# A change to a kernel

A Trainium2 kernel in Tile for eight cores. Each change is traced through the code before it is run; then its result is given, and at the end why.

## The inputs

From the reference program:

~~~python
D_MODEL = 1024
BATCH = 1
SEQ = 512
DEPTH = 2
N_MIXERS = 2
N_RET = (DEPTH + 1) // 2
N_LRU = DEPTH // 2
RET_HEADS = D_MODEL // 256
RET_DK = 256
RET_DV = 2 * RET_DK
RET_QK_W = RET_HEADS * RET_DK
RET_V_W = RET_HEADS * RET_DV
RET_CHUNK = 128
ROPE_BASE = 10000.0
LRU_WIDTH = 1536
LRU_BLOCK = 256
LRU_BLOCKS = LRU_WIDTH // LRU_BLOCK
LRU_CONV = 4
LRU_C = 8.0
D_FF = ((8 * D_MODEL // 3 + 255) // 256) * 256
NORM_EPS = 1e-6
kernel_name = "hybrid_retention_rglru_sandwich"
_drawn_inputs = setup_float32
def setup_float32(seed: int = 0) -> dict:
    key = jax.random.key(0)
    ks = jax.random.split(key, 16)
    f32 = jnp.float32
    def normal(k, shape, fan_in):
        return jax.random.normal(k, shape, f32) * (fan_in ** -0.5)
    x = jax.random.normal(ks[0], (BATCH, SEQ, D_MODEL), f32)
    ret_w_in = normal(ks[1], (N_RET, D_MODEL, 2 * RET_QK_W + 2 * RET_V_W), D_MODEL)
    ret_w_out = normal(ks[2], (N_RET, RET_V_W, D_MODEL), RET_V_W)
    lru_w_in = normal(ks[3], (N_LRU, D_MODEL, 2 * LRU_WIDTH), D_MODEL)
    lru_conv_w = normal(ks[4], (N_LRU, LRU_CONV, LRU_WIDTH), LRU_CONV)
    lru_conv_b = 0.01 * jax.random.normal(ks[5], (N_LRU, LRU_WIDTH), f32)
    lru_gate_w = normal(ks[6], (N_LRU, 2, LRU_BLOCKS, LRU_BLOCK, LRU_BLOCK), LRU_BLOCK)
    lru_gate_b = 0.01 * jax.random.normal(ks[7], (N_LRU, 2, LRU_BLOCKS, LRU_BLOCK), f32)
    a0 = jax.random.uniform(ks[8], (N_LRU, LRU_WIDTH), f32, minval=0.9, maxval=0.999)
    lru_a_param = jnp.log(a0) - jnp.log1p(-a0)
    lru_w_out = normal(ks[9], (N_LRU, LRU_WIDTH, D_MODEL), LRU_WIDTH)
    norm_g = 1.0 + 0.02 * jax.random.normal(ks[10], (DEPTH, 4, D_MODEL), f32)
    ffn_w_in = normal(ks[11], (DEPTH, D_MODEL, 2 * D_FF), D_MODEL)
    ffn_w_out = normal(ks[12], (DEPTH, D_FF, D_MODEL), D_FF)
    return {"x": x, "ret_w_in": ret_w_in, "ret_w_out": ret_w_out,
            "lru_w_in": lru_w_in, "lru_conv_w": lru_conv_w, "lru_conv_b": lru_conv_b,
            "lru_gate_w": lru_gate_w, "lru_gate_b": lru_gate_b, "lru_a_param": lru_a_param,
            "lru_w_out": lru_w_out, "norm_g": norm_g,
            "ffn_w_in": ffn_w_in, "ffn_w_out": ffn_w_out}
def setup_float32(seed=0):
    import zlib
    import numpy as np
    out = dict(_drawn_inputs(seed))
    spreads = {}
    factors = {'lru_gate_b': 22.854}
    for name, (base, spread) in spreads.items():
        noise = np.random.default_rng([zlib.crc32(name.encode()), seed]).standard_normal(out[name].shape)
        drawn = base * np.exp(spread * noise) if base else spread * noise
        out[name] = __import__('jax').numpy.asarray(drawn.astype(out[name].dtype))
    for name, factor in factors.items():
        out[name] = (out[name] * factor).astype(out[name].dtype)
    return out
def setup_inputs():
    return {k: jnp.asarray(v).astype(jnp.bfloat16) for k, v in setup_float32(0).items()}
~~~

## The kernel

This version passes the check below. Parts that the changes do not touch are left out, as marked.

~~~python
import math
import numpy as np
import ml_dtypes
import concourse.bass as bass
from concourse import mybir
from concourse.libnrt import PhysicalAddress, get_dma_mask_from_physical, logical_to_physical_core_id
BF = mybir.dt.bfloat16
F32 = mybir.dt.float32
ACT = mybir.ActivationFunctionType
ALU = mybir.AluOpType
EPS = 1e-6
D = 1024
# ... lines 13 to 21 left out
def p2p(tc, cc, plan):
    for arm in tc.SwitchCoreId([mybir.EngineType.Pool]):
        me = arm.logical % 8
        src = arm.pa.phys
        items = plan(me)
        legal = []
        for (r, dst, s, ne, sem) in items:
            pd = phys_of(arm, r)
            legal.append((pd, get_dma_mask_from_physical(src, pd) if pd != src else 0xFFFF))
        taken, masks = 0, [0] * len(items)
        for i in sorted(range(len(items)), key=lambda i: bin(legal[i][1]).count("1")):
            free = [e for e in range(16) if (legal[i][1] & ~taken) >> e & 1]
            if len(items) <= 4 and items[i][3] < 4:
                rot = (me % 4) * items[i][3] % len(free)
                free = free[rot:] + free[:rot]
            free = free[: items[i][3]]
            assert len(free) == items[i][3]
            masks[i] = sum(1 << e for e in free)
            taken |= masks[i]
        ts = []
        for i, (r, dst, s, ne, sem) in enumerate(items):
            pa = PhysicalAddress.from_phys(legal[i][0])
            ts.append(bass.RemoteDMATransfer(
                dma_engine_mask=masks[i], src=s,
                dst=bass.Dst(dst, rid=pa.rid, pnc=pa.pnc, write_sem=sem.sem)))
        if ts:
            cc.remote_dma_fused(ts)
# ... lines 49 to 51 left out
    S4 = np.zeros((128, 32), np.float32)
    Bq = np.zeros((128, 128), np.float32)
# ... lines 54 to 69 left out
        F, H, fo = (3 * f + 1) // 2, 1 + 3 * (f // 2), f % 2
# ... lines 71 to 80 left out
        for c, row in col.items():
# ... lines 82 to 108 left out
        self.ops, self.bufs = {}, bufs
        self.tiles = {k: [] for k in bufs}
    def op(self, name, eng, dur, fn=None, deps=(), alloc=()):
        assert name not in self.ops
        self.ops[name] = (eng, dur, fn, tuple(deps), tuple(alloc))
        return name
# ... lines 115 to 118 left out
    def run(self, free, fill=None):
# ... lines 120 to 160 left out
                prev = self.tiles["pout"][-2] if len(self.tiles["pout"]) >= 2 else ()
                reps = int(gap * 0.6 / 0.133)
                if reps and all(r in end for r in prev):
                    self.tiles["pout"].append(())
# ... lines 165 to 173 left out
def kernel(tc, ins, outs):
# ... lines 175 to 182 left out
    V, S, G = nc.vector, nc.scalar, nc.gpsimd
    last = {}
    def mm(*a, **k):
        i = nc.tensor.matmul(*a, **k)
        last["pe"] = i
        return i
    def dma(gate=False, **k):
        i = nc.sync.dma_start(**k)
        if gate and "pe" in last:
            tc.add_manual_dep(i.ins, last.get("gate", last["pe"]).ins.name,
                              mybir.DependencyInfo(mybir.DependencyClass.Sync, mybir.DependencyReason.DATA), reason="pace")
        return i
    def bc(ap, n, pos):
        sh = list(ap.shape)
        sh.insert(pos, n)
        return ap.unsqueeze(pos).to_broadcast(sh)
    with tc.sbuf_pool(name="wp", bufs=1) as wp, tc.sbuf_pool(name="sp", bufs=1) as sp, \
# ... lines 200 to 202 left out
        def big(shape=(128, 512), dt=F32):
            return pa_.tile(list(shape), dt, name="pbig", tag="pbig")
        def misc(shape, dt=F32):
            return pm_.tile(shape, dt, name="pmisc", tag="pmisc")
        def stat(shape):
            return pm_.tile(shape, F32, name="pstat", tag="pstat")
        fin = [sp.tile([128, 8, 256], BF, name=f"fin{c}") for c in range(2)]
# ... lines 210 to 250 left out
        wf = [None, None]
# ... lines 252 to 259 left out
        def ffn_tail(l):
            wi, _, wt = wf[l]
            G.tensor_copy(wt[:, :, 0:64], wi[:, :, 640:704])
            G.tensor_copy(wt[:, :, 64:128], wi[:, :, 1344:1408])
# ... lines 264 to 276 left out
        lru = {}
        def lru_pieces():
            wlru = wp.tile([128, 12 * 1024], BF, name="wlru", tag="W1")
            wu = wlru[:, 0:4096].rearrange("p (k c) -> p k c", k=8)
            wy = wlru[:, 4096:7168].rearrange("p (k c) -> p k c", k=8)
            wlo = wlru[:, 7168:10240].rearrange("p (k c) -> p k c", k=3)
            wgF = wlru[:, 10240:11264].rearrange("p (g k c) -> p g k c", g=2, k=2)
            wgH = wlru[:, 11264:11776].rearrange("p (g k c) -> p g k c", g=2, k=2)
# ... lines 285 to 287 left out
            lo = ins["lru_w_out"][0]
# ... lines 289 to 307 left out
        gpost = sp.tile([128, 256], BF, name="gpost")
# ... lines 309 to 316 left out
        def pump(gen, n=1):
            for _ in range(n):
                next(gen, None)
        kT_o = sp.tile([128, 2, 256], BF, name="kT_o")
        v_o = sp.tile([128, 2, 512], BF, name="v_o")
        rsb = [[sp.tile([128, D], BF, name=f"rs{b}{c}") for c in range(2)] for b in range(2)]
        hTa = [[sp.tile([128, 4, 8, 32], BF, name=f"hTa{b}{c}") for c in range(2)] for b in range(2)]
        halo = [sp.tile([128, 8, 3], BF, name=f"halo{c}") for c in range(2)]
        cin = [sp.tile([128, 3], F32, name=f"cin{c}") for c in range(2)]
        dummy = [sp.tile([128, 6], BF, name=f"dummy{c}") for c in range(2)]
        onesD = sp.tile([128, 128], BF, name="onesD")
# ... lines 328 to 332 left out
        c16 = sp.tile([128, 1], F32, name="c16")
        G.memset(c16[:], 1.0)
        epsc = sp.tile([128, 1], F32, name="epsc")
# ... lines 336 to 339 left out
        ident = tabA[:, 0:128]
        S4 = tabA[:, 128:160]
# ... lines 342 to 344 left out
        Bq = tabC[:, 514:642]
        Lm = tabB[:, 768:1280].rearrange("p (q c) -> p q c", q=4)
        def rsqrt(src, n, name):
            y = tp.tile([128, n], F32, name=f"ny{n}", bufs=4)
            S.activation(y[:], src, ACT.Ln, bias=epsc[:])
            S.activation(y[:], y[:], ACT.Exp, scale=-0.5)
            return y
        with tc.collective(replica_groups=[list(range(8))], shared_outs=[t[:] for t in shared], sems=24) as cc:
            sems = list(cc.sems)
            new_sem = lambda: sems.pop(0)
            W0 = chain(ffn_in_pieces(0), ffn_out_pieces(0))
            W1 = chain(lru_pieces())
            hT0 = sp.tile([128, 8, 256], BF, name="hT0", tag="h0")
            gT = sp.tile([128, 64], F32, name="gT")
            rst = [None, None]
            nrst = [tp.tile([128, 1], F32, name="nrst") for c in range(2)]
            ss2 = tp.tile([128, 2], F32, name="ss")
            ss = [ss2[:, c:c + 1] for c in range(2)]
            def fill(n, w=None):
                w = big() if w is None else w
                for _ in range(n):
                    nc.tensor.matmul(w[:], onesD[:], wfill[:, 0:w.shape[1]], start=True, stop=True)
# ... lines 367 to 377 left out
            def xstat(c):
                junk = tp.tile([128, D], BF, name="junk", tag="part")
# ... lines 380 to 397 left out
            def proj_fm(w, nc_=1):
                ps = big((128, 2, 256))
# ... lines 400 to 418 left out
            for c in range(2):
                dg = tp.tile([128, 128], F32, name="dg", tag="hs")
# ... lines 421 to 429 left out
            s = new_sem()
            p2p(tc, cc, lambda me: [((me + 4) % 8, kT_o[:], kT[:], 8, s)])
            def proj_tm(w, c):
                ps = big()
# ... lines 434 to 437 left out
            for c in range(2):
                ps = proj_tm(wv, c)
                last["gate"] = S.activation(v[:, c, :], ps[:], ACT.Identity, scale=rst[c])
            s2 = new_sem()
# ... lines 442 to 449 left out
            def gproj(c):
                ps = proj_tm(wg, c)
# ... lines 452 to 458 left out
            cc.wait_inc(s, 8, acquire=[kT_o[:]], expected_ns=2500)
            P1 = sp.tile([128, 2, 256], BF, name="P1", tag="P1")
            P2 = sp.tile([128, 2, 128], BF, name="P2")
            srcs = [(kT, 0), (kT_o, 0), (kT, 1), (kT_o, 1)]
            for i in (0, 1, 2, 3):
                kt, c = srcs[i]
                n = 256 if i < 2 else 128
                ps = big((128, n))
                for m in range(2):
                    mm(ps[:], kt[:, m, 128 * c:128 * c + 128], qT[:, m, 256 - n:256], start=(m == 0), stop=(m == 1))
                dst = P1[:, i, :] if i < 2 else P2[:, i - 2, :]
                off = 256 * i if i < 2 else 512 + 128 * (i - 2)
                V.tensor_tensor(dst, ps[:], tabB[:, off:off + n], ALU.mult)
            cc.wait_inc(s2, 8, acquire=[v_o[:]], expected_ns=2500)
            def av(c, sgf=None):
# ... lines 474 to 482 left out
                st = tp.tile([128, 6], F32, name="bst")
# ... lines 484 to 496 left out
            def out_proj(lhs, w, nk, dst, klast=128, scale=None):
                pt = tp.tile([128, D], BF, name="part")
                for lo, n in ((0, 512), (512, 256), (768, 256)):
                    ps = po_.tile([128, n], F32, name="pout", tag="pout")
                    for k in range(nk):
                        kk = klast if k == nk - 1 else 128
                        mm(ps[:], lhs(k)[0:kk], w(k)[0:kk, lo:lo + n], start=(k == 0), stop=(k == nk - 1))
                    if lo == 512:
                        if scale is None:
                            V.tensor_copy(pt[:, lo:lo + n], ps[:])
                        else:
                            V.tensor_scalar(pt[:, lo:lo + n], ps[:], scale, None, ALU.mult)
                    elif scale is None:
                        last["rs"] = S.copy(pt[:, lo:lo + n], ps[:])
                    else:
                        last["rs"] = S.activation(pt[:, lo:lo + n], ps[:], ACT.Identity, scale=scale)
                    if lo == 0:
                        yield
                s = new_sem()
                p2p(tc, cc, lambda me: [((me // 4) * 4 + j, dst[32 * (me % 4):32 * (me % 4) + 32, :],
                                         pt[32 * j:32 * j + 32, :], 4, s) for j in range(4)])
                rs_sem.append(s)
                yield
            rs_sem = []
            def finish_attn(c, og, rr):
                pt = misc([128, 4, 128], BF)
                for i in range(4):
                    nc.tensor.transpose(pt[:, i, :], og[:, 128 * i:128 * i + 128], ident)
                ogT = tp.tile([128, 4, 128], BF, name="ogT", tag="xg")
# ... lines 526 to 613 stand in the diff
                V.tensor_scalar(hb[:], prm[:, 20:26], -1.0, None, ALU.mult)
                V.tensor_scalar(nsp[:], prm[:, 26:29], -1.0, 0.0, ALU.mult, ALU.max)
                V.tensor_tensor(nsp[:], nsp[:], ab[:], ALU.add)
                V.tensor_scalar(nsp[:], nsp[:], -8.0, None, ALU.mult)
            upre = [sp.tile([128, 4, 131], BF, name=f"upre{c}") for c in range(2)]
# ... lines 619 to 629 stand in the diff
                        mm(t["m"][:, k, :], rs[:, 128 * k:128 * k + 128], S4, start=True, stop=True)
                def sq():
                    t["sq"] = tp.tile([128, 8, 32], BF, name="sq")
                    S.activation(t["sq"][:], t["m"], ACT.Square)
                def mg():
                    t["mg"] = tp.tile([128, 8, 32], F32, name="mg")
                    V.tensor_tensor(t["mg"][:], t["m"], bc(gT[:, g1:g1 + 8], 32, 2), ALU.mult)
# ... lines 637 to 642 left out
                def ln():
                    t["r"] = tp.tile([128, 32], F32, name="ny32", bufs=4)
                    S.activation(t["r"][:], t["st"][:], ACT.Ln, bias=epsc[:])
                def ex():
                    S.activation(t["r"][:], t["r"][:], ACT.Exp, scale=-0.5)
                def mr():
                    V.tensor_tensor(t["mg"][:], t["mg"][:], bc(t["r"][:], 8, 1), ALU.mult)
                def xn():
                    x = sp.tile([128, 8, 32], F32, name=f"xn{b}{c}", tag=f"xn{b}{c}")
                    V.tensor_tensor(x[:], t["mg"][:], xres[c], ALU.add)
                    xres[c] = x[:]
                def sq2():
                    t["sq2"] = tp.tile([128, 8, 32], BF, name="sq2")
                    S.activation(t["sq2"][:], xres[c], ACT.Square)
                def xg():
                    t["xg"] = tp.tile([128, 8, 32], F32, name="xg")
                    V.tensor_tensor(t["xg"][:], xres[c], bc(gT[:, g2:g2 + 8], 32, 2), ALU.mult)
                def hs():
                    h = tp.tile([128, 8, 32], BF, name="hs")
                    last["gate"] = V.tensor_tensor(h[:], t["xg"][:], bc(t["r"][:], 8, 1), ALU.mult)
                    s = new_sem()
                    p2p(tc, cc, lambda me: [((me // 4) * 4 + j, dst[:, me % 4], h[:], 4, s) for j in range(4)])
                    ag_wait[c] = [(s, 16, dst)]
                    if with_halo:
                        hh = tp.tile([128, 8, 3], BF, name="hh")
                        V.tensor_copy(hh[:], h[:, :, 29:32])
                        sh = new_sem()
# ... lines 670 to 675 stand in the diff
                o(P + "mg", "DVE", 0.34, mg, [P + "sq"])
                o(P + "st", "PE", 0.2, stats("sq"), [P + "sq"], [("pstat", [P + "ln"])])
                o(P + "ln", "ACT", 0.17, ln, [P + "st"])
                o(P + "ex", "ACT", 0.12, ex, [P + "ln"])
                o(P + "mr", "DVE", 0.34, mr, [P + "mg", P + "ex"])
                o(P + "xn", "DVE", 0.34, xn, [P + "mr"])
                o(P + "sq2", "ACT", 0.31, sq2, [P + "xn"])
                o(P + "xg", "DVE", 0.34, xg, [P + "xn"])
                o(P + "st2", "PE", 0.2, stats("sq2"), [P + "sq2"], [("pstat", [P + "ln2"])])
# ... lines 685 to 692 stand in the diff
                        if i == 0:
                            t["pt"] = tp.tile([128, D], BF, name="part")
                        t[i] = po_.tile([128, n], F32, name="pout", tag="pout")
                        for k in range(nk):
                            kk = klast if k == nk - 1 else 128
                            mm(t[i][:], lhs(k)[0:kk], w(k)[0:kk, lo:lo + n], start=(k == 0), stop=(k == nk - 1))
                    return go
                def cps(i, lo, n, f):
                    def go():
                        ins_ = f(t["pt"][:, lo:lo + n], t[i][:])
                        if i == 2:
                            last["gate"] = ins_
                            s = new_sem()
# ... lines 706 to 726 stand in the diff
                h = tp.tile(lt3, F32, name=f"lh{c}", bufs=1)
                if c == 0:
                    y = tp.tile(lt3, F32, name="ly0", bufs=1)
                    er, ei = [tp.tile(lt3, F32, name="ez", tag="th") for g in range(2)]
                    swb, ib, ys = [tp.tile(lt3, BF, name=f"lb{i}", bufs=1) for i in range(3)]
                    er, ei, swb, ib, ys = er[:], ei[:], swb[:], ib[:], ys[:]
                else:
# ... lines 734 to 736 left out
                    ys1 = sp.tile(lt3, BF, name="ys1", tag="P1")
                    er, ei, swb, ib, ys = e2[:, 0], e2[:, 1], b2[:, 0], b2[:, 1], ys1[:]
                def u(hh):
                    def go():
                        if hh == 0:
                            gathered(c)
                        t["pu", hh] = big((128, 2, 128))
# ... lines 744 to 759 stand in the diff
                    else:
                        ht = tp.tile([128, 4, 3], F32, name="ht")
                        V.tensor_scalar(ht[:], upre[0][:, :, 128:131], m01[:, 1:2], None, ALU.mult)
                        V.scalar_tensor_tensor(up[:, :, 0:3], t["ph"][:], m01[:, 0:1], ht[:], ALU.mult, ALU.add)
                def conv(hh):
                    def go():
                        pc = t["pc", hh] = big((128, 2, 128))
                        for i in range(2):
                            ii = 2 * hh + i
                            for j in range(4):
                                mm(pc[:, i, :], dgc[:, 4 * ii + j, :], up[:, ii, j:j + 128], start=(j == 0), stop=False)
                            mm(pc[:, i, :], prow[:], bc(sel[:, 16 + ii], 128, 1), start=False, stop=True)
                    return go
                def ub(hh):
                    def go():
                        if "ub" not in t:
                            t["ub"] = tp.tile([128, 4, 128], BF, name="ub")
                        (S.copy if hh == 0 else V.tensor_copy)(t["ub"][:, 2 * hh:2 * hh + 2, :], t["pc", hh][:])
                    return go
                def gate(g):
                    def go():
                        pz = t["pz", g] = big((128, 3, 128))
                        for m in range(3):
# ... lines 783 to 791 stand in the diff
                    return lambda: S.activation(e, t["pz", g][:], ACT.Exp, scale=-1.0)
                def sg2(e):
                    return lambda: S.activation(e, e, ACT.Ln, bias=c16[:])
                def sg3(d_, e):
                    return lambda: S.activation(d_, e, ACT.Exp, scale=-1.0)
                def av_():
                    for m in range(3):
                        S.activation(a[:, m, :], er[:, m, :], ACT.Exp, scale=nsp[:, m:m + 1])
                def h1(m):
                    ini = 0.0 if c == 0 else carry["i"][:, m:m + 1]
                    return V.tensor_tensor_scan(h[:, m, :], a[:, m, :], swb[:, m, :], ini, ALU.mult, ALU.add)
                def he():
                    hend = tp.tile([128, 3], F32, name="hend")
# ... lines 805 to 815 stand in the diff
                    cc.wait_inc(t["s"], 8, acquire=[cin[c][:]], expected_ns=1400)
                    t["i2"] = tp.tile([128, 3], F32, name="i2")
                    if c == 0:
                        V.tensor_scalar(t["i2"][:], cin[c][:], m01[:, 1:2], None, ALU.mult)
                    else:
                        V.scalar_tensor_tensor(t["i2"][:], cin[c][:], m01[:, 0:1], carry["i"][:], ALU.mult, ALU.add)
# ... lines 822 to 832 left out
                    V.tensor_scalar(carry["i"][:], h[:, :, 127], m01[:, 1:2], None, ALU.mult)
                o = lambda n, *r, **k: Z.op(P + n, r[0], r[1], r[2], [P + d if d.startswith(".") is False else d[1:] for d in r[3]], **k)
                al = lambda *rd: [("pbig", [P + r for r in rd])]
                o("u0", "PE", 1.06, u(0), ["." + arrived], alloc=al("ua"))
                o("ua", "ACT", 0.27, lambda: S.copy(up[:, 0:2, 3:131], t["pu", 0][:]), ["u0"])
                o("hl", "PE", 0.85, hl, ["u0"], alloc=[("pout", [P + "hx"])])
# ... lines 839 to 846 stand in the diff
                o("r1", "ACT", 0.37, sg1(er, 0), ["zr"])
                o("r2", "ACT", 0.45, sg2(er), ["r1"])
                o("r3", "ACT", 0.42, sg3(er, er), ["r2"])
                o("a", "ACT", 0.88, av_, ["r3"])
                o("s1", "DVE", 0.47, lambda: V.scalar_tensor_tensor(er, a[:], 1.0 - 2.0 ** -24, a[:], ALU.min, ALU.mult), ["a"])
                o("s2", "ACT", 0.45, lambda: S.activation(er, er, ACT.Ln, scale=-1.0, bias=c16[:]), ["s1"])
                o("s3", "ACT", 0.42, lambda: S.activation(swb, er, ACT.Exp, scale=0.5), ["s2"])
# ... lines 854 to 867 left out
                o("y4", "ACT", 0.45, lambda: S.activation(y[:], y[:], ACT.Ln, bias=c16[:]), ["y3"])
                o("y5", "ACT", 0.42, lambda: S.activation(y[:], y[:], ACT.Exp, scale=-1.0), ["y4"])
                o("y6", "DVE", 0.47, lambda: V.tensor_tensor(ys, y[:], t["py"][:], ALU.mult), ["y5"])
                o("ci", "DVE", 0.13, ci, ["cin"])
                o("hy0", "DVE", 0.38, lambda: hy(0), ["ci"])
                o("hy1", "DVE", 0.6, lambda: hy(1), ["hy0", "y6"])
                o("hy2", "DVE", 0.8, lambda: hy(2), ["hy1"])
# ... lines 875 to 883 stand in the diff
                    def go():
                        if j == i == 0:
                            gathered(c)
                            t["act"] = tp.tile([128, 6, 128], BF, name="act")
                        n, m = len(tiles), tiles[i]
                        if i == 0:
                            t["g", j], t["u", j] = big((128, n, 128)), big((128, n, 128))
# ... lines 891 to 894 left out
                        t["dst", j] = t["act"][:, tiles[0]:tiles[0] + n, :]
                        t["shape", j] = [128, n, 128]
                    return go
                def tail():
# ... lines 899 to 903 left out
                def e1(j):
                    def go():
                        sh = t["shape", j]
                        e = tp.tile([128] + sh[1:], F32, name="eg", tag="E")
                        t["e", j] = e[0:sh[0]]
                        S.activation(t["e", j], t["gv", j], ACT.Exp, scale=-1.0)
                    return go
                names = []
                for j, tiles in enumerate(((0, 1), (2, 3), (4,), None)):
                    q = f"{P}{j}"
# ... lines 914 to 920 stand in the diff
                            Z.op(q + z, "PE", 1.06, mms(j, tiles, i), pre,
                                 [("pbig", [q + "e1", q + "m1"]), ("pbig", [q + "m2"])] if i == 0 else [])
                            pre = [q + z]
                    Z.op(q + "e1", "ACT", 0.12 + 0.08 * n, e1(j), [q + "g"], [("E", [q + "m2"])])
                    Z.op(q + "e2", "ACT", 0.2 + 0.08 * n, lambda j=j: S.activation(t["e", j], t["e", j], ACT.Ln, bias=c16[0:t["shape", j][0]]), [q + "e1"])
                    Z.op(q + "e3", "ACT", 0.12 + 0.1 * n, lambda j=j: S.activation(t["e", j], t["e", j], ACT.Exp, scale=-1.0), [q + "e2"])
# ... lines 927 to 978 stand in the diff
            sg1 = gproj(1)
            adv(A0)
            A1 = finish_attn(1, *av(1, sg1))
            adv(A0)
            adv(A0)
            after_rs(W0, 2)
# ... lines 985 to 991 left out
            xres = [xT[:, :, 0:32], xT[:, :, 32:64]]
# ... lines 993 to 995 left out
            S.copy(prm[:], pv[:])
            tapcol = lambda j, i: prm[:, 2 * j + i:2 * j + i + 1] if i < 2 else prm[:, 8 + 4 * (i - 2) + j:9 + 4 * (i - 2) + j]
            ab = sp.tile([128, 3], F32, name="ab")
            S.activation(ab[:], prm[:, 26:29], ACT.Abs)
            S.activation(ab[:], ab[:], ACT.Exp, scale=-1.0)
# ... lines 1001 to 1067 stand in the diff
~~~

## The check

Each version is built for the chip and then run in the instruction-level simulator with its race detector on. The run must end, and the outputs must be finite and agree with the reference within bounds. A version can fail by a data race, a semaphore race, a deadlock, NaN or inf, wrong values, a read of memory that it has not written, or a refusal by the build. The simulator fills memory that was never written with NaN and refuses most reads of bytes that still belong to an earlier tile. Tile gives a tile its slot at its first write; tiles of one tag take their slots in the order in which the code first writes them, while other ready work may be reordered; a deadlock over slots is found when the kernel is built.

## Change 1, to the kernel above

~~~diff
--- before.py
+++ after.py
@@ -526,88 +526,16 @@
                 V.tensor_copy(ogT[:], pt[:])
                 yield
                 yield from out_proj(lambda k: ogT[:, k, :], lambda k: wro[:, k, :], 4, rsb[0][c], scale=rr[:])
-            def post(b, c, g1, g2, dst, with_halo=False):
-                rs = rsb[b % 2][c]
-                cc.wait_inc(rs_sem.pop(0), 16, acquire=[rs[:]], expected_ns=2200)
-                ps = misc([128, 256])
-                pmv = ps[:].rearrange("p (k t) -> p k t", k=8)
-                for k in range(8):
-                    mm(pmv[:, k, :], rs[:, 128 * k:128 * k + 128], S4, start=True, stop=True)
-                sq = tp.tile([128, 8, 32], BF, name="sq")
-                S.activation(sq[:], pmv, ACT.Square)
-                mg = tp.tile([128, 8, 32], F32, name="mg")
-                V.tensor_tensor(mg[:], pmv, bc(gT[:, g1:g1 + 8], 32, 2), ALU.mult)
-                yield
-                st = stat([128, 64])
-                for k in range(8):
-                    mm(st[:, 0:32], onesD[:], sq[:, k, :], start=(k == 0), stop=(k == 7))
-                r = rsqrt(st[:, 0:32], 32, "p")
-                V.tensor_tensor(mg[:], mg[:], bc(r[:], 8, 1), ALU.mult)
-                xn = sp.tile([128, 8, 32], F32, name=f"xn{b}{c}", tag=f"xn{b}{c}")
-                V.tensor_tensor(xn[:], mg[:], xres[c], ALU.add)
-                xres[c] = xn[:]
-                sq2 = tp.tile([128, 8, 32], BF, name="sq2")
-                S.activation(sq2[:], xn[:], ACT.Square)
-                xg = tp.tile([128, 8, 32], F32, name="xg")
-                V.tensor_tensor(xg[:], xn[:], bc(gT[:, g2:g2 + 8], 32, 2), ALU.mult)
-                yield
-                for k in range(8):
-                    mm(st[:, 32:64], onesD[:], sq2[:, k, :], start=(k == 0), stop=(k == 7))
-                r2 = rsqrt(st[:, 32:64], 32, "p")
-                hs = tp.tile([128, 8, 32], BF, name="hs")
-                V.tensor_tensor(hs[:], xg[:], bc(r2[:], 8, 1), ALU.mult)
-                s = new_sem()
-                p2p(tc, cc, lambda me: [((me // 4) * 4 + j, dst[:, me % 4], hs[:], 4, s) for j in range(4)])
-                ag_wait[c] = [(s, 16, dst)]
-                if with_halo:
-                    hh = tp.tile([128, 8, 3], BF, name="hh")
-                    V.tensor_copy(hh[:], hs[:, :, 29:32])
-                    sh = new_sem()
-                    p2p(tc, cc, lambda me: [((1 - me // 4) * 4 + j, halo[c][:], hh[:], 2, sh) for j in range(4)]
-                        if me % 4 == 3 else [])
-                    ag_wait[c].append((sh, 2, halo[c]))
-                yield
             ag_wait = [None, None]
             def gathered(c):
                 s, n, t = ag_wait[c].pop(0)
                 cc.wait_inc(s, n, acquire=[t[:]], expected_ns=2200)
-            def silu_mul(dst, g, u, shape):
-                e = tp.tile([128] + shape[1:], F32, name="eg", tag="E")
-                ev = e[0:shape[0]]
-                S.activation(ev, g, ACT.Exp, scale=-1.0)
-                S.activation(ev, ev, ACT.Ln, bias=c16[0:shape[0]])
-                S.activation(ev, ev, ACT.Exp, scale=-1.0)
-                V.tensor_tensor(ev, ev, g, ALU.mult)
-                V.tensor_tensor(dst, u, ev, ALU.mult)
-            def ffn(l, c, hT, dst):
-                wi, wo, wt = wf[l]
-                gathered(c)
-                hv = lambda k: hT[:, :, k, :]
-                act = tp.tile([128, 6, 128], BF, name="act")
-                for tiles in ((0, 1), (2, 3), (4,)):
-                    n = len(tiles)
-                    pgt = big((128, n, 128))
-                    put = big((128, n, 128))
-                    for i, m in enumerate(tiles):
-                        for (d_, off) in ((pgt, 0), (put, 704)):
-                            for k in range(8):
-                                mm(d_[:, i, :], wi[:, k, off + 128 * m:off + 128 * m + 128], hv(k), start=(k == 0), stop=(k == 7))
-                        if i == n - 1:
-                            silu_mul(act[:, tiles[0]:tiles[0] + n, :], pgt[:], put[:], [128, n, 128])
-                        yield
-                ptl = big((128, 128))
-                for k in range(8):
-                    mm(ptl[:], wt[:, k, :], hv(k), start=(k == 0), stop=(k == 7))
-                silu_mul(act[0:64, 5, :], ptl[0:64, :], ptl[64:128, :], [64, 128])
-                yield
-                yield from out_proj(lambda k: act[:, k, :], wf[l][1], 6, dst, klast=64)
-            dgc = None
-            def conv_diags():
-                nonlocal dgc
-                dgc = sp.tile([128, 16, 128], BF, name="dgc", tag="dgc")
+            dgc = sp.tile([128, 16, 128], BF, name="dgc", tag="dgc")
+            def diag_ops(ready):
                 for i in range(4):
                     for j in range(4):
-                        G.tensor_scalar(dgc[:, 4 * i + j, :], ident, tapcol(j, i), None, ALU.mult)
+                        Z.op(f"dg{i}{j}", "POOL", 0.6,
+                             lambda i=i, j=j: G.tensor_scalar(dgc[:, 4 * i + j, :], ident, tapcol(j, i), None, ALU.mult), [ready])
             hb = sp.tile([128, 6], F32, name="hb")
             nsp = sp.tile([128, 3], F32, name="nsp")
             def lru_params():
@@ -619,11 +547,11 @@
             hend0 = sp.tile([128, 3], F32, name="hend0")
             zero = sp.tile([128, 1], F32, name="zero")
             G.memset(zero[:], 0.0)
-            def post_ops(P, b, c, g1, g2, dst, ready, take, with_halo=False):
+            def post_ops(P, b, c, g1, g2, dst, ready, src, with_halo=False, loads=None):
                 t = {}
                 rs = rsb[b % 2][c]
                 def w():
-                    cc.wait_inc(take(), 16, acquire=[rs[:]], expected_ns=1400)
+                    cc.wait_inc(rsd[src], 16, acquire=[rs[:]], expected_ns=1400)
                     ps = misc([128, 256])
                     t["m"] = ps[:].rearrange("p (k t) -> p k t", k=8)
                     for k in range(8):
@@ -670,6 +598,7 @@
                         p2p(tc, cc, lambda me: [((1 - me // 4) * 4 + j, halo[c][:], hh[:], 2, sh) for j in range(4)]
                             if me % 4 == 3 else [])
                         ag_wait[c].append((sh, 2, halo[c]))
+                    paced(loads)
                 o = Z.op
                 o(P + "w", "PE", 0.2, w, [ready], [("pmisc", [P + "sq", P + "mg"])])
                 o(P + "sq", "ACT", 0.27, sq, [P + "w"])
@@ -685,8 +614,12 @@
                 o(P + "ln2", "ACT", 0.17, ln, [P + "st2"])
                 o(P + "ex2", "ACT", 0.12, ex, [P + "ln2"])
                 o(P + "hs", "DVE", 0.42 if with_halo else 0.34, hs, [P + "xg", P + "ex2"])
-                o(P + "sent", None, 1.5, None, [P + "hs"])
-            def out_ops(P, lhs, w, nk, dst, deps, sent, klast=128):
+                o(P + "sent", None, 2.0, None, [P + "hs"])
+            def paced(loads):
+                if loads is not None:
+                    loads()
+                last.pop("gate", None)
+            def out_ops(P, lhs, w, nk, dst, deps, klast=128, loads=None):
                 t = {}
                 def mms(i, lo, n):
                     def go():
@@ -706,21 +639,19 @@
                             pt = t["pt"]
                             p2p(tc, cc, lambda me: [((me // 4) * 4 + j, dst[32 * (me % 4):32 * (me % 4) + 32, :],
                                                      pt[32 * j:32 * j + 32, :], 4, s) for j in range(4)])
-                            sent(s)
-                            pump(W2, 4)
-                            last.pop("gate")
+                            rsd[P] = s
+                            paced(loads)
                     return go
                 for i, (lo, n, eng, f) in enumerate(((0, 512, "ACT", S.copy), (512, 256, "DVE", V.tensor_copy),
                                                      (768, 256, "ACT", S.copy))):
                     Z.op(f"{P}o{i}", "PE", nk * n * 0.42e-3, mms(i, lo, n), deps if i == 0 else [f"{P}o{i - 1}"],
                          [("pout", [f"{P}p{i}"])])
-                    Z.op(f"{P}p{i}", eng, (0.48, 0.34, 0.27)[i], cps(i, lo, n, f), [f"{P}o{i}"])
-                Z.op(P + "rs", None, 1.5, None, [f"{P}p{i}" for i in range(3)])
+                    Z.op(f"{P}p{i}", eng, (0.48, 0.34, 0.27)[i], cps(i, lo, n, f), [f"{P}o{i}"] + ([f"{P}p0", f"{P}p1"] if i == 2 else []))
+                Z.op(P + "rs", None, 2.0, None, [f"{P}p{i}" for i in range(3)])
             lt3 = [128, 3, 128]
             carry = {}
-            def lru_ops(P, c, arrived):
+            def lru_ops(P, c, arrived, loads):
                 hT, dst, up = hTa[1][c], rsb[0][c], upre[c]
-                wu, wy, wgF, wgH = lru["wu"], lru["wy"], lru["wgF"], lru["wgH"]
                 hv = lambda k: hT[:, :, k, :]
                 t = {}
                 a = tp.tile(lt3, F32, name=f"la{c}", bufs=1)
@@ -744,16 +675,14 @@
                         for i in range(2):
                             for k in range(8):
                                 o = 256 * hh + 128 * i
-                                mm(t["pu", hh][:, i, :], wu[:, k, o:o + 128], hv(k), start=(k == 0), stop=(k == 7))
-                        if hh == 0 and c == 0:
-                            pump(W2, 7)
+                                mm(t["pu", hh][:, i, :], lru["wu"][:, k, o:o + 128], hv(k), start=(k == 0), stop=(k == 7))
                     return go
                 def hl():
                     gathered(c)
                     t["ph"] = po_.tile([128, 4, 3], F32, name="pout", tag="pout")
                     for i in range(4):
                         for k in range(8):
-                            mm(t["ph"][:, i, :], wu[:, k, 128 * i:128 * i + 128], halo[c][:, k, :], start=(k == 0), stop=(k == 7))
+                            mm(t["ph"][:, i, :], lru["wu"][:, k, 128 * i:128 * i + 128], halo[c][:, k, :], start=(k == 0), stop=(k == 7))
                 def hx():
                     if c == 0:
                         V.tensor_scalar(up[:, :, 0:3], t["ph"][:], m01[:, 1:2], None, ALU.mult)
@@ -783,9 +712,9 @@
                             mm(pz[:, m, :], prow[:], bc(sel[:, 20 + 3 * g + m], 128, 1), start=True, stop=False)
                             for k in range(2):
                                 if m < 2:
-                                    l, r = wgF[:, g, k, 128 * m:128 * m + 128], t["ub"][:, k, :]
+                                    l, r = lru["wgF"][:, g, k, 128 * m:128 * m + 128], t["ub"][:, k, :]
                                 else:
-                                    l, r = wgH[:, g, k, :], t["ub"][:, 2 + k, :]
+                                    l, r = lru["wgH"][:, g, k, :], t["ub"][:, 2 + k, :]
                                 mm(pz[:, m, :], l, r, start=False, stop=(k == 1))
                     return go
                 def sg1(e, g):
@@ -805,11 +734,12 @@
                     last["gate"] = V.tensor_copy(hend[:], h[:, :, 127])
                     s = t["s"] = new_sem()
                     p2p(tc, cc, lambda me: [((me + 4) % 8, cin[c][:], hend[:], 8, s)])
+                    last.pop("gate", None)
                 def ymm():
                     t["py"] = big((128, 3, 128))
                     for i in range(3):
                         for k in range(8):
-                            mm(t["py"][:, i, :], wy[:, k, 128 * i:128 * i + 128], hv(k), start=(k == 0), stop=(k == 7))
+                            mm(t["py"][:, i, :], lru["wy"][:, k, 128 * i:128 * i + 128], hv(k), start=(k == 0), stop=(k == 7))
                 def y2():
                     V.scalar_tensor_tensor(y[:], y[:], 1.0 / 0.044715, t["py"][:], ALU.add, ALU.mult)
                 def ci():
@@ -839,8 +769,8 @@
                 o("u1", "PE", 1.06, u(1), ["hl"], alloc=al("ud"))
                 o("ud", "DVE", 0.34, lambda: V.tensor_copy(up[:, 2:4, 3:131], t["pu", 1][:]), ["u1"])
                 o("hx", "DVE", 0.15 if c == 0 else 0.3, hx, ["hl"] if c == 0 else ["hl", ".R0.ud", ".R0.ua"])
-                o("c0", "PE", 0.66, conv(0), ["ua", "hx"], alloc=al("b0"))
-                o("c1", "PE", 0.66, conv(1), ["ud", "hx"], alloc=al("b1"))
+                o("c0", "PE", 0.66, conv(0), ["ua", "hx"] + [f".dg{i}{j}" for i in range(2) for j in range(4)], alloc=al("b0"))
+                o("c1", "PE", 0.66, conv(1), ["ud", "hx"] + [f".dg{i}{j}" for i in range(2, 4) for j in range(4)], alloc=al("b1"))
                 o("b0", "ACT", 0.27, ub(0), ["c0"])
                 o("b1", "DVE", 0.34, ub(1), ["c1"])
                 o("zr", "PE", 0.6, gate(0), ["b0", "b1"], alloc=al("r1"))
@@ -875,9 +805,9 @@
                 if c == 0:
                     o("cy", "DVE", 0.13, cy, ["hy2"])
                 out_ops(P, lambda k: t["hy"][:, k, :], lambda k: lru["wlo"][:, k, :], 3, dst, [P + "hy2"],
-                        lambda s: rsd.__setitem__(P, s))
+                        loads=loads)
             rsd = {}
-            def ffn_ops(P, l, c, hT, dst, arrived):
+            def ffn_ops(P, l, c, hT, dst, arrived, tail_op, loads=None):
                 hv = lambda k: hT[:, :, k, :]
                 t = {}
                 def mms(j, tiles, i):
@@ -914,7 +844,7 @@
                     n = len(tiles) if tiles else 1
                     pre = [arrived] if j == 0 else [f"{P}{j - 1}g"]
                     if tiles is None:
-                        Z.op(q + "g", "PE", 0.53, tail, pre + [P + "tail"], [("pbig", [q + "e1", q + "m1", q + "m2"])])
+                        Z.op(q + "g", "PE", 0.53, tail, pre + [tail_op], [("pbig", [q + "e1", q + "m1", q + "m2"])])
                     else:
                         for i in range(n):
                             z = "g" if i == n - 1 else "h"
@@ -927,52 +857,73 @@
                     Z.op(q + "m1", "DVE", 0.07 + 0.134 * n, lambda j=j: V.tensor_tensor(t["e", j], t["e", j], t["gv", j], ALU.mult), [q + "e3"])
                     Z.op(q + "m2", "DVE", 0.07 + 0.134 * n, lambda j=j: V.tensor_tensor(t["dst", j], t["uv", j], t["e", j], ALU.mult), [q + "m1"])
                     names.append(q + "m2")
-                out_ops(P, lambda k: t["act"][:, k, :], lambda k: wf[l][1](k), 6, dst, names, rs_sem.append, klast=64)
+                out_ops(P, lambda k: t["act"][:, k, :], lambda k: wf[l][1](k), 6, dst, names, klast=64, loads=loads)
             identF = sp.tile([128, 128], F32, name="identF")
             xq = [None, None]
-            def residual_tm(c):
-                pt = misc([128, 2, 128])
-                xv = xres[c].rearrange("p (q u) t -> p u q t", u=2)
-                tmp = tp.tile([128, 2, 4, 32], F32, name="xqt", tag="mg")
-                G.tensor_copy(tmp[:], xv)
-                for u in range(2):
-                    nc.tensor.transpose(pt[:, u, :], tmp[:, u].rearrange("p q t -> p (q t)"), identF[:])
-                t = sp.tile([128, 256], F32, name=f"xq{c}")
-                S.copy(t[:], pt[:].rearrange("p u d -> p (u d)"))
-                xq[c] = t
-            def last_post(c):
+            def resid_ops(P, c, ready, after=()):
+                t = {}
+                def a():
+                    t["t"] = tp.tile([128, 2, 4, 32], F32, name="xqt", bufs=1)
+                    G.tensor_copy(t["t"][:], xres[c].rearrange("p (q u) t -> p u q t", u=2))
+                def b():
+                    t["p"] = misc([128, 2, 128])
+                    for u in range(2):
+                        nc.tensor.transpose(t["p"][:, u, :], t["t"][:, u].rearrange("p q t -> p (q t)"), identF[:])
+                def e():
+                    xq[c] = sp.tile([128, 256], F32, name=f"xq{c}")
+                    S.copy(xq[c][:], t["p"][:].rearrange("p u d -> p (u d)"))
+                Z.op(P + "a", "POOL", 0.34, a, [ready] + list(after))
+                Z.op(P + "b", "PE", 0.45, b, [P + "a"], [("pmisc", [P + "e"])])
+                Z.op(P + "e", "ACT", 0.27, e, [P + "b"])
+            def last_ops(P, c, ready, src, resid):
+                t = {}
                 rs = rsb[1][c]
-                cc.wait_inc(rs_sem.pop(0), 16, acquire=[rs[:]], expected_ns=2200)
-                ps = misc([128, 256])
-                for q in range(4):
-                    mm(ps[:, 0:256], Lm[:, q, :], rs[:, 256 * q:256 * q + 256], start=(q == 0), stop=(q == 3))
-                junk = tp.tile([128, 256], BF, name="junk2")
-                sl = tp.tile([128, 1], F32, name="ss2")
-                S.activation(junk[:], ps[:, 0:256], ACT.Square, accum_out=sl[:])
-                t = tp.tile([128, 256], F32, name="pn")
-                V.tensor_tensor(t[:], ps[:, 0:256], gpost[:], ALU.mult)
-                yield
-                st = stat([128, 1])
-                mm(st[:], Bq, sl[:], start=True, stop=True)
-                r = rsqrt(st[:], 1, "l")
-                xo = tp.tile([128, 256], BF, name="xo")
-                V.scalar_tensor_tensor(xo[:], t[:], r[:], xq[c][:], ALU.mult, ALU.add)
-                slot = lambda me: me if c == 0 else (me + 4) % 8
-                z = slot(0)
-                s = new_sem()
-                p2p(tc, cc, lambda me: [] if me == 0 else [(0, fin[c][:, slot(me), :], xo[:], 2, s)]
-                    + [(me, dummy[c][:, 2 * i:2 * i + 2], xo[:, 0:2], n, s) for i, n in enumerate((8, 4, 2))])
-                V.tensor_copy(fin[c][:, z, :], xo[:])
-                yield
-                others = [fin[c][:, 1:8, :]] if c == 0 else [fin[c][:, 0:4, :], fin[c][:, 5:8, :]]
-                cc.wait_inc(s, 14, acquire=others + [dummy[c][:]], expected_ns=2500)
-                row = 256 * c
-                for q in range(4):
-                    eng = nc.sync if q % 2 == 0 or c == 0 else nc.scalar
-                    eng.dma_start(
-                        out=out[0, row:row + 256, 256 * q:256 * q + 256].rearrange("(r t) c -> t r c", t=32),
-                        in_=fin[c][32 * q:32 * q + 32, :, :])
-                yield
+                def w():
+                    cc.wait_inc(rsd[src], 16, acquire=[rs[:]], expected_ns=1400)
+                    t["p"] = misc([128, 256])
+                    for q in range(4):
+                        mm(t["p"][:], Lm[:, q, :], rs[:, 256 * q:256 * q + 256], start=(q == 0), stop=(q == 3))
+                def sq():
+                    junk = tp.tile([128, 256], BF, name="junk2")
+                    t["sl"] = tp.tile([128, 1], F32, name="ss2")
+                    S.activation(junk[:], t["p"][:], ACT.Square, accum_out=t["sl"][:])
+                def mg():
+                    t["t"] = tp.tile([128, 256], F32, name="pn")
+                    V.tensor_tensor(t["t"][:], t["p"][:], gpost[:], ALU.mult)
+                def st():
+                    t["st"] = stat([128, 1])
+                    mm(t["st"][:], Bq, t["sl"][:], start=True, stop=True)
+                def ln():
+                    t["r"] = tp.tile([128, 1], F32, name="nyl")
+                    S.activation(t["r"][:], t["st"][:], ACT.Ln, bias=epsc[:])
+                def ex():
+                    S.activation(t["r"][:], t["r"][:], ACT.Exp, scale=-0.5)
+                def xo():
+                    x = tp.tile([128, 256], BF, name="xo")
+                    V.scalar_tensor_tensor(x[:], t["t"][:], t["r"][:], xq[c][:], ALU.mult, ALU.add)
+                    slot = lambda me: me if c == 0 else (me + 4) % 8
+                    s = t["s"] = new_sem()
+                    p2p(tc, cc, lambda me: [] if me == 0 else [(0, fin[c][:, slot(me), :], x[:], 2, s)]
+                        + [(me, dummy[c][:, 2 * i:2 * i + 2], x[:, 0:2], n, s) for i, n in enumerate((8, 4, 2))])
+                    V.tensor_copy(fin[c][:, slot(0), :], x[:])
+                def dout():
+                    others = [fin[c][:, 1:8, :]] if c == 0 else [fin[c][:, 0:4, :], fin[c][:, 5:8, :]]
+                    cc.wait_inc(t["s"], 14, acquire=others + [dummy[c][:]], expected_ns=2500)
+                    row = 256 * c
+                    for q in range(4):
+                        eng = nc.sync if q % 2 == 0 or c == 0 else nc.scalar
+                        eng.dma_start(
+                            out=out[0, row:row + 256, 256 * q:256 * q + 256].rearrange("(r t) c -> t r c", t=32),
+                            in_=fin[c][32 * q:32 * q + 32, :, :])
+                o = Z.op
+                o(P + "w", "PE", 0.5, w, [ready], [("pmisc", [P + "sq", P + "mg"])])
+                o(P + "sq", "ACT", 0.37, sq, [P + "w"])
+                o(P + "mg", "DVE", 0.34, mg, [P + "sq"])
+                o(P + "st", "PE", 0.05, st, [P + "sq"], [("pstat", [P + "ln"])])
+                o(P + "ln", "ACT", 0.15, ln, [P + "st"])
+                o(P + "ex", "ACT", 0.1, ex, [P + "ln"])
+                o(P + "xo", "DVE", 0.6, xo, [P + "mg", P + "ex", resid + "e"])
+                o(P + "out", None, 4.0, dout, [P + "xo"])
             W2 = chain(ffn_in_pieces(1), ffn_out_pieces(1), gpost_pieces())
             adv = lambda g, n=1: [next(g, None) for _ in range(n)]
             A0 = finish_attn(0, *av(0, sg0))
@@ -1001,67 +952,28 @@
             S.activation(ab[:], ab[:], ACT.Ln, bias=c16[:])
             lru_params()
             G.tensor_copy(identF[:], ident)
+            rsd = {"A0.": rs_sem.pop(0), "A1.": rs_sem.pop(0)}
+            Z = Sched({"pbig": 4, "pout": 2, "pmisc": 1, "pstat": 1, "E": 2})
+            Z.op("arr0", None, 0.8)
+            Z.op("arr1", None, 2.5)
+            post_ops("P0.", 0, 0, 8, 16, hTa[0][0], "arr0", "A0.", loads=lambda: pump(W0, 4))
+            post_ops("P1.", 0, 1, 8, 16, hTa[0][1], "arr1", "A1.", loads=lambda: pump(W1, 8))
+            Z.op("E.tail", "POOL", 1.2, lambda: ffn_tail(0), ["P1.hs"])
+            diag_ops("P1.hs")
+            ffn_ops("E0.", 0, 0, hTa[0][0], rsb[1][0], "P0.sent", "E.tail", loads=lambda: (pump(W1, 2), pump(W2, 4)))
+            ffn_ops("E1.", 0, 1, hTa[0][1], rsb[1][1], "P1.sent", "E.tail", loads=lambda: pump(W2, 2))
+            post_ops("Q0.", 1, 0, 24, 32, hTa[1][0], "E0.rs", "E0.", True, loads=lambda: pump(W2, 2))
+            post_ops("Q1.", 1, 1, 24, 32, hTa[1][1], "E1.rs", "E1.", True)
+            lru_ops("R0.", 0, "Q0.sent", lambda: pump(W2, 4))
+            lru_ops("R1.", 1, "Q1.sent", lambda: pump(W2, 1))
+            post_ops("T0.", 2, 0, 40, 48, hTa[0][0], "R0.rs", "R0.")
+            post_ops("T1.", 2, 1, 40, 48, hTa[0][1], "R1.rs", "R1.")
+            resid_ops("X0.", 0, "T0.xn")
+            resid_ops("X1.", 1, "T1.xn", ["X0.b"])
+            Z.op("F.tail", "POOL", 1.2, lambda: ffn_tail(1), ["R0.rs"])
+            ffn_ops("F0.", 1, 0, hTa[0][0], rsb[1][0], "T0.sent", "F.tail")
+            ffn_ops("F1.", 1, 1, hTa[0][1], rsb[1][1], "T1.sent", "F.tail")
+            last_ops("U0.", 0, "F0.rs", "F0.", "X0.")
+            last_ops("U1.", 1, "F1.rs", "F1.", "X1.")
+            Z.run({"PE": 0.8, "ACT": 1.8, "DVE": 1.0}, lambda n: fill(n, po_.tile([128, 256], F32, name="pout", tag="pout")))
             order.__exit__(None, None, None)
-            P0, P1_ = post(0, 0, 8, 16, hTa[0][0]), post(0, 1, 8, 16, hTa[0][1])
-            adv(P0)
-            fill(3)
-            adv(P0)
-            fill(3)
-            adv(P0)
-            pump(W0, 4)
-            adv(P1_)
-            fill(3)
-            adv(P1_)
-            fill(4)
-            adv(P1_)
-            ffn_tail(0)
-            conv_diags()
-            F0 = ffn(0, 0, hTa[0][0], rsb[1][0])
-            F1 = ffn(0, 1, hTa[0][1], rsb[1][1])
-            for _ in range(8):
-                adv(F0)
-                pump(W1)
-            Q0 = post(1, 0, 24, 32, hTa[1][0], True)
-            adv(F1)
-            pump(W1)
-            adv(F1)
-            pump(W1)
-            adv(F1)
-            pump(W1)
-            adv(Q0)
-            adv(F1)
-            adv(Q0)
-            adv(F1, 2)
-            pump(W1)
-            adv(Q0)
-            adv(F1)
-            pump(W1, 8)
-            pump(W2, 1)
-            adv(F1)
-            Z = Sched({"pbig": 4, "pout": 2, "pmisc": 1, "pstat": 1, "E": 2})
-            with tc.manual_schedule(engines={mybir.EngineType.Activation, mybir.EngineType.DVE}):
-                Z.op("arr0", None, 0.0)
-                Z.op("arr1", None, 2.0)
-                post_ops("Q1.", 1, 1, 24, 32, hTa[1][1], "arr1", lambda: rs_sem.pop(0), True)
-                lru_ops("R0.", 0, "arr0")
-                lru_ops("R1.", 1, "Q1.sent")
-                post_ops("T0.", 2, 0, 40, 48, hTa[0][0], "R0.rs", lambda: rsd["R0."])
-                post_ops("T1.", 2, 1, 40, 48, hTa[0][1], "R1.rs", lambda: rsd["R1."])
-                Z.op("F0.tail", "POOL", 1.2, lambda: ffn_tail(1), ["R0.rs"])
-                ffn_ops("F0.", 1, 0, hTa[0][0], rsb[1][0], "T0.sent")
-                Z.op("rest", None, 11.0, None, ["T1.sent", "F0.o2"])
-                Z.run({"PE": 0.0, "ACT": 0.3, "DVE": 0.0}, lambda n: fill(n, po_.tile([128, 256], F32, name="pout", tag="pout")))
-            last.pop("gate", None)
-            F1 = ffn(1, 1, hTa[0][1], rsb[1][1])
-            U0, U1 = last_post(0), last_post(1)
-            adv(F1, 2)
-            residual_tm(0)
-            adv(F1)
-            adv(U0)
-            adv(F1)
-            adv(U0)
-            adv(F1, 3)
-            adv(U0)
-            residual_tm(1)
-            adv(F1)
-            adv(U1, 3)
~~~

### Trace

1. The hunks in order.
 - The old `post`, `silu_mul`, `ffn` and `conv_diags` go. `dgc` becomes an early `sp` tile and `diag_ops` writes it on Pool.
 - `post_ops` takes its semaphore from `rsd[src]` and gains `paced(loads)`.
 - `out_ops` stores `rsd[P]`, and `p2` now depends on `p0` and `p1`.
 - `lru_ops` reads `lru[...]` lazily, drops its `pump(W2, 7)`, and `c0`/`c1` name the `dg` ops.
 - `ffn_ops` takes `tail_op`.
 - `resid_ops` and `last_ops` replace `residual_tm` and the generator `last_post` (`pmisc`, `pstat`, `xqt`, `fin`, `dummy`).
 - The main part puts everything in one `Z` before `order.__exit__`.

2. Are the reduce-scatter semaphores matched with their waits? `rsd = {"A0.": rs_sem.pop(0), "A1.": rs_sem.pop(0)}`: Python evaluates left to right, and `out_proj` appended A0's semaphore, then A1's. The interleaving at A0/A1 is partly printed: `A1` is made after `adv(A0)`, and A0 is advanced further. `out_ops` then sets `rsd["E0."]` in the function of `E0.p2`. `Q0.w` depends on `E0.rs`, which depends on p0, p1 and p2, so the key exists. The same holds for R0→T0 and F0→U0. Each wait is for 16: four senders times four engines.

3. Does the semaphore supply hold? Two for kT and v, two for A, two for P, two for E, four for Q with halo, four for R (cin and out), two each for T, F and U make 22 on the printed lines, against `sems=24`. Each stream takes its own from `new_sem()`, which pops it from the list, so no wait can be met by another stream's increments.

4. Is `pt` complete when the transfer is issued? `p2p` reads `pt[32 * j:32 * j + 32, :]`, all 1024 columns. The added dependency makes `p2` come after p0 (columns 0–511) and p1 (512–767) in trace order, so Tile sees all three writers before the reader. This closes.

5. Are `dgc`'s bytes written before they are read? `conv(hh)` reads `dgc[:, 4 * ii + j, :]` with ii = 2·hh + i. For hh=0 that is 0–7, written by dg00..dg13; for hh=1 it is 8–15, written by dg20..dg33. The `c0` and `c1` lists name exactly these: ".dg00" loses its dot and becomes "dg00", the op's name. The lambda binds i and j by default arguments. `tapcol` and `prm` exist before `diag_ops("P1.hs")` is called. Operands are SBUF on Pool, as GpSimd needs.

6. Are the weights loaded in time? For W0, `P0.hs` pumps 4, the same count as the removed code after `P0`. E0 waits for `P0.sent`, and `E.tail` waits for `P1.hs`, with P0 starting earlier (0.8 against 2.5).
 For W2, the old count before `F0.tail` was 1 + 7 + 4 = 12. The new one is 4 (E0) + 2 (E1) + 2 (Q0) + 4 (R0) = 12 before F0, then 1 after R1, fitting a last `gpost` piece.
 For W1, the old calls before R0 could make 8 + 3 + 1 + 8 = 20 steps; the new ones make 8 + 2 = 10. Whether `lru_pieces` has more than ten pieces is on left-out lines, and the old surplus may only have drained an exhausted generator. The split of 8 and 2 fits a count chosen exactly, but does not prove it.

7. Do gated loads hang? `dma(gate=True)` depends on `last["gate"]`, set just before in `hs` or `p2`. `paced` runs the loads and then pops with a default. The gating instruction precedes the load and does not read it. In `he`, the gate is set and popped after `p2p`, so no stale gate is left. The W2 loads at E0 may wait for an older tile's release, but E1's matmuls need no later W2 load. No cycle shows.

8. Can slots deadlock when E0/E1, P0/P1 and F0/F1 interleave? `act` gets its slot at the first `m2`. With one slot, E1's first m2 would wait for E0's o2, and a PE order with E1's matmuls first could lock. But `nrst` makes two tiles of one name in `tp` without a `bufs` argument, both live, and `er, ei` are two `th` tiles, both live. So `tp` gives at least two slots. E0 and E1 take two; F0 needs E0's, long finished. `mg`, `xg`, `hs` and `part` hold at most a pair likewise. `ny32` has 4. `xqt` has `bufs=1`, but `X1.a` lists `X0.b`, its last reader.

9. Do the PSUM allocations match the pools? `pmisc` is taken by post's `w` until `sq` and `mg`, by `X.b` until `X.e`, and by `U.w` until `sq` and `mg`: each list names all readers. `pstat` is freed by `ln`. `pbig` in `c0` is freed by `b0`. GpSimd touches no PSUM: `X.a` copies SBUF `xres`. The Trainium skill forbids Pool in PSUM, and this respects it.

10. Can remote writes overwrite unread data? `hTa[0][0]` is filled by P0.hs and later by T0.hs. A core sends T0.hs only after receiving R0 partials from all four peers. Each peer's R0 follows its Q0 gather, which follows its E0 partial, made after its E0 matmuls read the buffer. `rsb[1][0]` is read by Q0.w before F0 partials can leave, through the same chain. `halo`, `cin` and `dummy` are filled once per c.

11. Is `ag_wait` in order? `hs` assigns the list; E pops one entry, Q assigns two, `u0` pops the gather and `hl` the halo. `hl` depends on `u0`. T assigns one and F pops it. No empty pop appears.

12. Are the final ops right? `xo` needs `resid + "e"`, so `xq[c]` is a tile by then. `gpost` is pumped by R1's p2, before T1 and, on the scheduler's timing, before U0; if U0 traced first the tile would be unwritten, but U0 comes after F0, behind about ten microseconds of work. `fin` slots and the count 14 are unchanged (8+4+2, or seven senders times 2).
 `U0.out` is an op of engine None with a function. The printed earlier None ops with no engine carry `None` as function; whether `run` calls such a function is in left-out lines. The signature keeps the two fields separate, which suggests a call, but nothing printed settles it.

13. Lazy lookups: `lru["wu"]`, `wgF`, `wgH`, `wy` resolve when `u0`, `c0` and the later ops are traced, after the W1 pumps. The early locals are gone from all printed uses.

14. Weighing: no certain fault follows from the printed lines. The riskiest new access is the interleaved E0/E1 use of `act`, closed by the two live `nrst` tiles that show `tp` has two slots. The unsettled points are the number of W1 pieces and the None-engine `dout`. The forecast is that the version passes.

Verdict before the run: it passes the check (chance of passing: 71 in 100).

### Result

The version passed the check.

## Why change 1 passed

A near version read memory that it had not written, or went out of bounds:

~~~text
concourse.bass_interp.WorkerFailure: Worker process crashed during simulation: 1 (exit code 1), 2 (exit code 1), 3 (exit code 1), 4 (exit code 1), 5 (exit code 1), 6 (exit code 1), 7 (exit code 1), 8 (exit code 1)
Worker 1 raised RuntimeError: Attempt to read data for sbuf tensor part_7428 (id: 159) accessed memory that's potentially conflicting with
- part_3989 (line 627, id: 127)
(The other workers' errors are in this exc
~~~

From that version to this one:

~~~diff
--- before.py
+++ after.py
@@ -647,5 +647,5 @@
                     Z.op(f"{P}o{i}", "PE", nk * n * 0.42e-3, mms(i, lo, n), deps if i == 0 else [f"{P}o{i - 1}"],
                          [("pout", [f"{P}p{i}"])])
-                    Z.op(f"{P}p{i}", eng, (0.48, 0.34, 0.27)[i], cps(i, lo, n, f), [f"{P}o{i}"])
+                    Z.op(f"{P}p{i}", eng, (0.48, 0.34, 0.27)[i], cps(i, lo, n, f), [f"{P}o{i}"] + ([f"{P}p0", f"{P}p1"] if i == 2 else []))
                 Z.op(P + "rs", None, 2.0, None, [f"{P}p{i}" for i in range(3)])
             lt3 = [128, 3, 128]
~~~

The place that could most easily have broken is the reduce-scatter send in `out_ops`. `cps` for i == 2 issues `p2p`, which reads `pt[32 * j:32 * j + 32, :]`, all 1024 columns, while its own copy writes only 768 to 1023. Columns 0 to 511 come from `p0` on ACT and 512 to 767 from `p1` on DVE. Tile takes dependencies from the order in which the code issues instructions, so a send traced before `p1` has no writer to wait for in those columns. The added `[f"{P}p0", f"{P}p1"] if i == 2` makes both writers come first.

The near version differs only there. Its message says a read of `part_7428` met bytes of `part_3989`: the slot's older tile still owned some columns. The missing columns are likely those of `p1`, since ACT and DVE are listed separately; the message does not name the pair.

The kernel before the change had the old dependency list too. Nothing printed there but the order chosen by `Z.run` put `p1` before `p2`. The change reschedules more work and gives other `free` values. The refusal of bytes of an earlier tile is the check's rule, shown by the message. On a chip the early send would likely carry stale partial sums (not run).

The trace in hindsight. The forecast was right. Step 4 decided it: it counts all three writers of `pt`, and its column ranges for `p0` and `p1` recount correctly, with the last 256 left to `p2` (512 + 256 + 256 = 1024).

Step 14 is false in "The riskiest new access is the interleaved E0/E1 use of `act`": the near run shows it is the read of `pt`, closed by the new dependency of `p2`. Step 13 is wrong in one name: `c0` looks up no key of `lru`, since `conv` reads `dgc`, `up`, `prow` and `sel`; `wgF` and `wgH` resolve in the gate matmuls, of which `zr` is printed. Its conclusion stands.

The other numbers recount: 22 semaphores on the printed lines, W2 12 against 12, W1 20 against 10, count 14.

Steps 6, 7 and 12 rested partly on left-out lines or a guess: the number of W1 pieces, the W2 slot release, the "about ten microseconds" before U0. The pass settles that ten W1 steps suffice and that the None-engine `dout` is called; it does not turn the timing of `gpost` into a dependency.

To carry over. When a scheduler decides the order in which code is issued and several engines fill one tile, check that the operation holding the send depends on every writer of the columns it reads, not only on its own copy.
